# A change to a kernel

A Trainium2 kernel in raw Bass. Each change is traced through the code before it is run; then its result is given, and at the end why.

## The inputs

From the reference program:

~~~python
D_MODEL = 2048
BATCH = 1
SEQ = 256
DEPTH = 1
EPS = 1e-6
Q_BLOCK = 128
NEG = -1e30
MLA_HEADS = 8
MLA_Q_RANK = 512
MLA_KV_RANK = 256
MLA_NOPE = 128
MLA_ROPE = 64
MLA_V = 128
ROPE_THETA = 10000.0
NSA_HEADS = 16
NSA_KV_GROUPS = 2
NSA_HPG = NSA_HEADS // NSA_KV_GROUPS
NSA_DK = 64
NSA_DV = 64
CMP_LEN = 32
CMP_STRIDE = 16
CMP_HIDDEN = 256
SEL_LEN = 64
SEL_TOPK = 16
WINDOW = 512
FORCE_BONUS = 1e4
NSA_KV_WIDTH = NSA_KV_GROUPS * (NSA_DK + NSA_DV)
MIX_WIDTH = MLA_HEADS * MLA_V + NSA_HEADS * NSA_DV
MLP_HIDDEN = 4 * D_MODEL
IN_SIZES = (MLA_Q_RANK, MLA_KV_RANK, MLA_ROPE, NSA_HEADS * NSA_DK,
            NSA_KV_WIDTH, NSA_KV_WIDTH, NSA_KV_WIDTH, 3 * NSA_HEADS)
IN_WIDTH = sum(IN_SIZES)
kernel_name = "hybrid_mla_nsa_block"
_drawn_inputs = setup_inputs
def setup_inputs(seed: int = 0) -> dict:
    key = jax.random.key(seed)
    ks = jax.random.split(key, 24)
    f32 = jnp.float32
    def w(k, shape, fan_in):
        return jax.random.normal(k, shape, f32) * (fan_in ** -0.5)
    def gain(k, shape):
        return 1.0 + 0.02 * jax.random.normal(k, shape, f32)
    L = DEPTH
    return {
        "x": jax.random.normal(ks[0], (BATCH, SEQ, D_MODEL), f32),
        "positions": jnp.broadcast_to(jnp.arange(SEQ, dtype=jnp.int32), (BATCH, SEQ)),
        "attn_norm_w": gain(ks[1], (L, D_MODEL)),
        "w_in": w(ks[2], (L, D_MODEL, IN_WIDTH), D_MODEL),
        "mla_q_norm_w": gain(ks[3], (L, MLA_Q_RANK)),
        "mla_w_uq": w(ks[4], (L, MLA_Q_RANK, MLA_HEADS * (MLA_NOPE + MLA_ROPE)), MLA_Q_RANK),
        "mla_kv_norm_w": gain(ks[5], (L, MLA_KV_RANK)),
        "mla_w_ukv": w(ks[6], (L, MLA_KV_RANK, MLA_HEADS * (MLA_NOPE + MLA_V)), MLA_KV_RANK),
        "cmp_pos_k": 0.1 * jax.random.normal(ks[7], (L, CMP_LEN, NSA_DK), f32),
        "cmp_pos_v": 0.1 * jax.random.normal(ks[8], (L, CMP_LEN, NSA_DV), f32),
        "cmp_w1_k": w(ks[9], (L, CMP_LEN * NSA_DK, CMP_HIDDEN), CMP_LEN * NSA_DK),
        "cmp_w2_k": w(ks[10], (L, CMP_HIDDEN, NSA_DK), CMP_HIDDEN),
        "cmp_w1_v": w(ks[11], (L, CMP_LEN * NSA_DV, CMP_HIDDEN), CMP_LEN * NSA_DV),
        "cmp_w2_v": w(ks[12], (L, CMP_HIDDEN, NSA_DV), CMP_HIDDEN),
        "mla_out_norm_w": gain(ks[13], (L, MLA_HEADS * MLA_V)),
        "nsa_out_norm_w": gain(ks[14], (L, NSA_HEADS * NSA_DV)),
        "w_o": w(ks[15], (L, MIX_WIDTH, D_MODEL), MIX_WIDTH),
        "mlp_norm_w": gain(ks[16], (L, D_MODEL)),
        "w_up": w(ks[17], (L, D_MODEL, MLP_HIDDEN), D_MODEL),
        "w_down": w(ks[18], (L, MLP_HIDDEN, D_MODEL), MLP_HIDDEN),
        "final_norm_w": gain(ks[19], (D_MODEL,)),
    }
def setup_inputs(seed=0):
    import zlib
    import numpy as np
    out = dict(_drawn_inputs(seed))
    spreads = {}
    factors = {'mla_q_norm_w': 5.986,
     'mla_kv_norm_w': 3.747,
     'cmp_pos_k': 8.0,
     'mla_out_norm_w': 5.162,
     'nsa_out_norm_w': 5.519,
     'mlp_norm_w': 3.818,
     'final_norm_w': 2.929}
    for name, (base, spread) in spreads.items():
        noise = np.random.default_rng([zlib.crc32(name.encode()), seed]).standard_normal(out[name].shape)
        drawn = base * np.exp(spread * noise) if base else spread * noise
        out[name] = __import__('jax').numpy.asarray(drawn.astype(out[name].dtype))
    for name, factor in factors.items():
        out[name] = (out[name] * factor).astype(out[name].dtype)
    return out
~~~

## The kernel

This version passes the check below. Parts that the changes do not touch are left out, as marked.

~~~python
from contextlib import ExitStack
import numpy as np
import concourse.bass as bass
from concourse import mybir
F32 = mybir.dt.float32
F32R = mybir.dt.float32r
I32 = mybir.dt.int32
ALU = mybir.AluOpType
ACT = mybir.ActivationFunctionType
AX = mybir.AxisListType
P = 128
T, D = 256, 2048
TT = T // P
KT = D // P
EPS = 1e-6
# ... lines 16 to 21 left out
HID = 4 * D
# ... lines 23 to 56 left out
LASTSTEP = {s[1]: i for i, s in enumerate(STEPS)}
SUM0 = NMLA + 9
PIECES = {NMLA + 4 + 10 * p: p for p in range(4)}
ROUND = [i for i, s in enumerate(STEPS) if s[0] != "cmp" or i in PIECES or i == SUM0]
TURN = {i: r for r, i in enumerate(ROUND)}
SOFT = {i: n for n, i in enumerate([i for i, s in enumerate(STEPS) if s[0] != "cmp"])}
# ... lines 63 to 86 left out
for _c in range(WO_M, WO_N + 4):
    for _n, _part in enumerate((0, 2, 1, 3)):
# ... lines 89 to 101 left out
def build(nc, a, out):
    with ExitStack() as ctx:
# ... lines 104 to 109 left out
        X_AT = (nc.sbuf_base + 31) // 32 * 32
# ... lines 111 to 124 left out
        sink, kd, e = seq(Y_AT, ("sink", [P, D], F32), ("kd", [P, 8, TT, 2, DK], F32))
# ... lines 126 to 140 left out
        ident, wcols, ones, r1, r1q, rc, rm, rn, ssq, root_w, A_AT = seq(
            F_AT, ("ident", [P, P], F32), ("wcols", [P, NPRM], F32), ("ones", [P, 1], F32), ("r1", [P, TT], F32),
            ("r1q", [P, TT], F32), ("rc", [P, 4], F32), ("rm", [P, TT], F32), ("rn", [P, TT], F32),
            ("ssq", [P, 16], F32), ("root_w", [P, 4], F32))
# ... lines 145 to 177 left out
        x_sb, _ = seq(C_END, ("x_sb", [P, TT, D], F32))
        h_sb, e = seq(Q_AT, ("h_sb", [P, TT, D], F32))
        assert e <= R_AT
        sink2, e = seq(C_END, ("sink2", [P, D], F32))
        assert e <= Q_AT
        acc, hid, e = seq(A_AT, ("acc", [P, TT, D], F32), ("hid", [P, 8, T], F32))
        assert e <= M_AT, (e, M_AT)
        fw, hidZ, e = seq(X_AT, ("fw", [P, D], F32), ("hidZ", [P, 2, 8, T], F32R))
        assert e <= Y_AT
        ps = ctx.enter_context(nc.psum_tensor("ps", [P, 8, 512], F32))
        flat = ps[:, :, :].rearrange("p b n -> p (b n)")
        def bank(b, n=512, p0=0, p1=P):
            return ps[p0:p1, b, 0:n]
        def pairs(ap):
            return ap.rearrange("p (k t) -> p k t", k=2)
        def sems(*names):
            return [ctx.enter_context(nc.semaphore(n)) for n in names]
        x_in = sems("x_in0", "x_in1", "x_in2", "x_in3")
        x_first, = sems("x_first")
        raw_in = sems(*[f"raw_in{n}" for n in range(RAW)])
        prm0_in, prm_in, cst_in, w2_in, h_in, fw_in, stored = sems("prm0_in", "prm_in", "cst_in", "w2_in", "h_in", "fw_in", "stored")
        hi_done, half_hi, lo_done, w_used, w_half = sems("hi_done", "half_hi", "lo_done", "w_used", "w_half")
        first_done, head_in, head_hi, head_lo = sems("first_done", "head_in", "head_hi", "head_lo")
        next_in, = sems("next_in")
        act_free, dve_free = sems("act_free", "dve_free")
        pool_c, dve_c = sems("pool_c", "dve_c")
        consts, warm, tables, prm_t, wcols_ok = sems("consts", "warm", "tables", "prm_t", "wcols_ok")
        xt_t, xt_hi, xt_lo, ct_t, ct_hi, ct_lo = sems("xt_t", "xt_hi", "xt_lo", "ct_t", "ct_hi", "ct_lo")
        ssq_ok, rs_ok, ang_ok, sin_ok = sems("ssq_ok", "rs_ok", "ang_ok", "sin_ok")
        c_norm, kpe_ok, qpe_out, qpr_ok, qn_out, kn_out, v_out = sems(
            "c_norm", "kpe_ok", "qpe_out", "qpr_ok", "qn_out", "kn_out", "v_out")
        kv_t, kv_out, qp_t, qp_out, blk_f, blk_hi, blk_ok = sems(
            "kv_t", "kv_out", "qp_t", "qp_out", "blk_f", "blk_hi", "blk_ok")
        v_zero, v_pad, half_ok = sems("v_zero", "v_pad", "half_ok")
        qn_lo, kh_ok, kn_lo, kp_lo, qs_hi, qs_lo = sems("qn_lo", "kh_ok", "kn_lo", "kp_lo", "qs_hi", "qs_lo")
        kd_ok, gexp, gate_ok, q_in, q_hi, q_lo, k_hi, rbc_ok, rr_t, rr_ok = sems(
            "kd_ok", "gexp", "gate_ok", "q_in", "q_hi", "q_lo", "k_hi", "rbc_ok", "rr_t", "rr_ok")
        g_sq, g_in, g_th, g_ok, g_t, g_turned, k_t, k_ok = sems(
            "g_sq", "g_in", "g_th", "g_ok", "g_t", "g_turned", "k_t", "k_ok")
        cs_t, cs_in, cs_sub, cs_exp, pc_ok, cb_ok = sems("cs_t", "cs_in", "cs_sub", "cs_exp", "pc_ok", "cb_ok")
        bias_ok, score_t, score_m, exp_ok, prob_ok, pt_t, pt_out, o_t = sems(
            "bias_ok", "score_t", "score_m", "exp_ok", "prob_ok", "pt_t", "pt_out", "o_t")
        y_out, y_sq, y_hi, y_lo, sq_sum, ysum_t, ysum_ok, yr_ok, guessed = sems(
            "y_out", "y_sq", "y_hi", "y_lo", "sq_sum", "ysum_t", "ysum_ok", "yr_ok", "guessed")
# ... lines 222 to 228 stand in the diff
        ukv = a["mla_w_ukv"][0].rearrange("(k p) (h e) -> p k h e", p=P, e=NOPE + MV)
        wo = a["w_o"][0].rearrange("(k p) n -> p k n", p=P)
        up = a["w_up"][0].rearrange("(k p) (g m n) -> p k g m n", p=P, g=G, m=2)
        dn = a["w_down"][0].rearrange("(g k p) n -> p g k n", p=P, g=G)
        cw1 = [a[n][0].rearrange("(k p) n -> p k n", p=P) for n in ("cmp_w1_k", "cmp_w1_v")]
        def chunk(c):
            if c < B_IN:
                return [win[:, 2 * c:2 * c + 2, 0:CW]], (2, CW)
            if c < UQ_PE:
                k = 2 * (c - B_IN)
# ... lines 239 to 268 left out
        o_rows = out[0].rearrange("(t p) d -> t p d", p=P)
# ... lines 270 to 276 left out
        def _(sp):
            sp.dma_start(prm0[:, :], a["attn_norm_w"][0].rearrange("(r p) -> r p", p=P)).then_inc(prm0_in, 16)
            def load_x(q):
                for t in range(TT):
                    part = slice(512 * q if q else 256, 512 * q + 512)
                    sp.dma_start(x_sb[:, t, part], x_rows[t][:, part]).then_inc(x_in[q], 16)
            for c in range(LOOP0):
                if c >= RAW:
                    sp.wait_ge(lo_done, c - RAW + 1)
                src, (b, w) = chunk(c)
                dst = raw[:, raw_slot(c), 0:b * w].rearrange("p (b w) -> p b w", b=b)
                if c < 2:
                    for k, landed in enumerate(((head_in, next_in)[c], raw_in[raw_slot(c)])):
                        sp.dma_start(dst[:, k, :], src[0][:, k, :]).then_inc(landed, 16)
                elif len(src) == 1:
                    sp.dma_start(dst, src[0]).then_inc(raw_in[raw_slot(c)], 16)
                else:
                    for k, piece in enumerate(src):
                        sp.dma_start(dst[:, k, :].rearrange("p (h e) -> p h e", h=piece.shape[1]), piece)\
# ... lines 296 to 298 left out
                if c == RAW - 1:
                    for src, row, n in TABLE:
                        sp.dma_start(prm[row - KT:row - KT + n, :], src).then_inc(prm_in, 16)
                    sp.dma_start(posi[:, :], a["positions"].rearrange("b (t p) -> p (b t)", p=P),
                                  allow_slow_non_contiguous=True).then_inc(cst_in, 16)
                    sp.dma_start(invf[:, :], a["inv_freq"].rearrange("(o d) -> o d", o=1).broadcast_to((P, HALF))).then_inc(cst_in, 16)
                    for twice in range(2):
                        sp.dma_start(w2k[:, :, twice, :], a["cmp_w2_k"][0].rearrange("(k p) n -> p k n", p=P)).then_inc(w2_in, 16)
                    sp.dma_start(w2v[:, :, :], a["cmp_w2_v"][0].rearrange("(k p) n -> p k n", p=P)).then_inc(w2_in, 16)
                if c == WO_M + 4:
                    sp.wait_ge(y_lo, MH)
                    for t in range(TT):
                        sp.dma_start(h_sb[:, t, :], x_rows[t]).then_inc(h_in, 16)
            with sp.Fori(1, G) as g:
                for j in range(GC):
                    sp.wait_ge(lo_done, LOOP0 - GC + j - RAW + 1 + GC * g)
# ... lines 315 to 317 left out
                        src = up[:, 4 * k:4 * k + 4, bass.ds(g, 1), half, :].rearrange("p a g n -> p a (g n)")
                    else:
                        k, n = 2 * k, half
                        src = dn[:, bass.ds(g - 1, 1), k:k + 2, 1024 * n:1024 * n + 1024].rearrange("p g a n -> p (g a) n")
                    sp.dma_start(dst, src).then_inc(raw_in[j % RAW], 16)
            for j in range(8):
                k, n = 2 * (j % 4), j // 4
                sp.wait_ge(lo_done, LOOP0 + GC * (G - 1) + j - RAW + 1)
                sp.dma_start(raw[:, j % RAW, :].rearrange("p (a n) -> p a n", a=2),
                             dn[:, G - 1, k:k + 2, 1024 * n:1024 * n + 1024]).then_inc(raw_in[j % RAW], 16)
            sp.wait_ge(w_used, LOOP0 + GC * (G - 1))
# ... lines 329 to 340 stand in the diff
        def _(pool):
            chain = [0]
            def link(ins):
                chain[0] += 1
                ins.then_inc(pool_c, 1)
                pool.wait_ge(pool_c, chain[0])
            link(pool.memset(ident[:, :], 0.0))
            link(pool.affine_select(out=ident[:, :], in_=ident[:, :], compare_op=ALU.not_equal, fill=1.0, base=0,
                                    pattern=[[-1, P]], channel_multiplier=1))
            pool.memset(ones[:, :], 1.0).then_inc(consts, 1)
            link(pool.memset(kc2[:, :, :, :].bitcast(F32), 0.0))
# ... lines 352 to 356 left out
            link(pool.tensor_tensor(dist[:, :], dist[:, :], mask[:, :], ALU.add))
# ... lines 358 to 361 left out
            pool.tensor_tensor(cdist[:, :, :], cdist[:, :, :], cm, ALU.add).then_inc(tables, 1)
            pool.wait_ge(tables, 1)
            def improve(y, square, w):
                for _ in range(3):
                    link(pool.tensor_tensor(w, y, y, ALU.mult))
                    link(pool.tensor_tensor(w, w, square, ALU.mult))
                    link(pool.tensor_scalar(w, w, -0.5, 1.5, ALU.mult, ALU.add))
                    link(pool.tensor_tensor(y, y, w, ALU.mult))
            pool.wait_ge(guessed, 1)
            improve(r1[:, :], ssq[:, 0:2], root_w[:, 0:2])
            pool.tensor_scalar(r1q[:, :], r1[:, :], -NSA_SCALE, None, ALU.mult).then_inc(rs_ok, 1)
            pool.wait_ge(guessed, 2)
            improve(rc[:, :], ssq[:, 2:6], root_w[:, :])
            pool.tensor_copy(root_w[:, :], rc[:, :]).then_inc(rs_ok, 1)
            def rotate(src, dst, heads, t):
# ... lines 377 to 385 left out
                return pool.tensor_tensor(y[:, :, 1, :], u, v, ALU.add)
# ... lines 387 to 392 left out
            for i, off in enumerate((0, 128, 64, 192, 256, 384, 512, 640)):
# ... lines 394 to 401 left out
            def sum_squares(u):
# ... lines 403 to 407 left out
                else:
                    pool.wait_ge(sq_sum, u)
                    pool.tensor_tensor(s, s, sq[:, u % 2, :], ALU.add).then_inc(sq_sum, 1)
            def root_of_sums(part, dst):
                pool.wait_ge(guessed, 3 + part)
                improve(dst, ssq[:, 6 + 2 * part:8 + 2 * part], root_w[:, 0:2])
# ... lines 414 to 430 left out
                    for e in range(2):
                        m = pool.memset(vpad[:, :, :, 2 * DK * e:2 * DK * e + DK], 0.0)
                    m.then_inc(v_zero, 1)
                for u in range(16):
                    if LASTSTEP[u] + LAG + 1 == i:
                        sum_squares(u)
                if i == LASTSTEP[MH] + LAG + 2:
                    root_of_sums(0, rm[:, :])
            pool.wait_ge(lo_done, MLP0 + 4)
            pool.memset(acc[:, :, :], 0.0).then_inc(acc0, 1)
            pool.wait_ge(fw_in, 16)
# ... lines 442 to 452 stand in the diff
        def sums_ready(eng, t, group, last):
            if t == 0:
                eng.wait_ge(first_done, group + 1)
            else:
                eng.wait_ge(w_used, last + 1)
        @block.scalar
        def _(act):
            for t in range(TT):
                act.dma_start(x_sb[:, t, 0:256], x_rows[t][:, 0:256]).then_inc(x_first, 16)
            act.wait_ge(consts, 1)
            act.activation(sink[:, 0:1], ones[:, :], ACT.Copy).then_inc(warm, 1)
# ... lines 464 to 477 left out
            def x_hi(k):
                act.wait_ge(xt_t, k + 1)
                act.activation(xT[:, 0, k, :], bank(4 + k % 4, T), ACT.Copy, scale=wcols[:, k:k + 1]).then_inc(xt_hi, 1)
            def c_hi(k):
                act.wait_ge(ct_t, k + 1)
                act.activation(cT[:, 0, k, :], bank(k % 4, T), ACT.Copy,
                               scale=wcols[:, PRM["c"] + k:PRM["c"] + k + 1]).then_inc(ct_hi, 1)
            def head_split_hi(c, b):
                act.wait_ge(raw_in[raw_slot(c)] if b else (head_in, next_in)[c], 16)
                part = slice(CW * b, CW * b + CW)
# ... lines 488 to 493 left out
            for c in range(2, 8):
# ... lines 495 to 497 left out
                if c in (5, 6):
# ... lines 499 to 504 left out
                    act.activation(sink[:, :], x_sb[:, t, :], ACT.Square, accum_out=ssq[:, t:t + 1]).then_inc(ssq_ok, 1)
# ... lines 506 to 510 left out
            for t in range(TT):
                sums_ready(act, t, 0, B_IN - 1)
                act.activation(c_sb[:, t, :], flat[:, 1024 * t:1024 * t + CW], ACT.Copy, scale=r1[:, t:t + 1]).then_inc(act_free, 1)
            n = 2
            for t in range(TT):
                act.wait_ge(act_free, t + 1)
                for i, (lo, hi) in enumerate(((0, QR), (QR, QR + KVR))):
                    act.wait_ge(ssq_ok, n)
                    n += 1
                    act.activation(sink[:, lo:hi], c_sb[:, t, lo:hi], ACT.Square,
                                   accum_out=ssq[:, 2 + 2 * i + t:3 + 2 * i + t]).then_inc(ssq_ok, 1)
# ... lines 522 to 530 left out
            for t in range(TT):
                sums_ready(act, t, 1, UQ_PE - 1)
                act.activation(kv_sb[:, t, :], flat[:, 2048 + 1024 * t:2048 + 1024 * t + BW], ACT.Copy,
                               scale=r1[:, t:t + 1]).then_inc(act_free, 1)
# ... lines 535 to 539 left out
            for t in range(TT):
                act.activation(qpe[:, t, :], bank(t), ACT.Copy, scale=-MLA_SCALE).then_inc(qpe_out, 1)
            split_hi(19)
            for i, b0 in ((0, 2), (1, 4)):
                act.wait_ge(w_used, UQ_NOPE + i + 1)
                for j in range(2):
                    act.activation(qh[:, 4 * i + 2 * j:4 * i + 2 * j + 2, :], pairs(bank(b0 + j)), ACT.Copy,
                                   scale=-MLA_SCALE).then_inc(qn_out, 1)
                if i:
                    for j in range(2):
                        act.wait_ge(kv_t, 1 + j)
                        src = pairs(bank(6 + j))
# ... lines 552 to 555 left out
            for j in range(4):
                act.activation(knT[:, 2 * j:2 * j + 2, :], pairs(bank(j)), ACT.Copy).then_inc(kn_out, 1)
# ... lines 558 to 560 left out
            def slot(i):
                j = i - LAG
                if 0 <= j < len(STEPS):
# ... lines 564 to 567 left out
                    act.activation(probT[0:r, j % 2, 0:w], bank(6, w, 0, r), ACT.Copy).then_inc(pt_out, 1)
                j = i - LAG - 1
                if j >= 0 and LASTSTEP[STEPS[j][1]] == j:
# ... lines 571 to 577 left out
                    act.activation(ysb[:, u % 2, :], bank(7, T), ACT.Copy).then_inc(y_out, 1)
# ... lines 579 to 593 left out
            for kind, i in PLAN:
# ... lines 595 to 598 left out
                elif i == "keys":
                    for j in range(2):
                        act.wait_ge(kv_t, j + 3)
                        act.activation(k2h[:, 2 * j:2 * j + 2, :], pairs(bank(j)), ACT.Copy).then_inc(k_hi, 1)
                elif i == "rope":
                    for j in range(2):
                        act.wait_ge(qp_t, j + 1)
                        for e in range(2):
                            r = slice(64 * e, 64 * e + 64)
                            m = act.activation(qs[r, 2 * j:2 * j + 2, e, :], pairs(bank(2 + j, 512, 64 * e, 64 * e + 64)), ACT.Copy)
# ... lines 609 to 613 left out
                elif i == "rotary_k":
                    act.wait_ge(qp_t, 3)
                    act.activation(kpT[:, :], bank(6, T), ACT.Copy).then_inc(qp_out, 1)
# ... lines 617 to 621 left out
                elif i == "norm_n":
                    act.activation(rc[:, 3:4], ones[:, :], ACT.Sqrt).then_inc(sqrt_table, 1)
                    act.wait_ge(ysum_ok, 2)
                    act.activation(rn[:, :], ssq[:, 8:10], ACT.Sqrt).then_inc(root_n, 1)
# ... lines 626 to 631 left out
                elif kind == "c":
                    act.wait_ge(q_in, i + 1)
                    high, full = queries(i)
                    for e in range(2):
                        r = slice(64 * e, 64 * e + 64)
                        act.activation(high[r, e, :, :], full[r, :, :], ACT.Copy).then_inc(q_hi, 1)
            def turned_hi(k):
                act.wait_ge(ht_t, k + 1)
                act.activation(xT[:, 0, k, :], bank(4 + k % 4, T), ACT.Copy,
# ... lines 641 to 654 left out
            for c in range(MLP0 + 1, LOOP0):
# ... lines 656 to 659 left out
                if c in (MLP0 + 3, MLP0 + 4):
                    t = c - MLP0 - 3
                    act.wait_ge(ssq_ok, 6 + t)
                    act.activation(sink2[:, :], h_sb[:, t, :], ACT.Square, accum_out=ssq[:, 10 + t:11 + t]).then_inc(ssq_ok, 1)
# ... lines 664 to 690 left out
            def square_sum(t, c0, c1, into, n):
                if n:
                    act.wait_ge(fsq, n)
                act.activation(sink2[:, 0:c1 - c0], h_sb[:, t, c0:c1], ACT.Square, accum_out=ssq[:, into:into + 1]).then_inc(fsq, 1)
# ... lines 695 to 698 left out
            for t in range(TT):
                act.wait_ge(added, t + 1)
                square_sum(t, 0, 1024, 12 + 2 * t, t)
            def square_root(t, last, before):
                act.wait_ge(fsq, before)
                act.wait_ge(rest_ok, t + 1)
                act.activation(rm[:, t:t + 1], ssq[:, last:last + 1], ACT.Sqrt, scale=1.0 / D, bias=ssq[:, 12 + 2 * t:13 + 2 * t])\
                    .then_inc(sqrt_ok, 1)
            act.wait_ge(last_in, 1)
            square_sum(0, 1024, D, 13, 2)
            square_root(0, 13, 3)
            act.wait_ge(root0, 1)
            act.wait_ge(weighted, 1)
            act.activation(h_sb[:, 0, 0:1024], h_sb[:, 0, 0:1024], ACT.Copy, scale=rc[:, 0:1]).then_inc(normed0, 1)
# ... lines 713 to 720 stand in the diff
                part = slice(512 * q, 512 * q + 512)
                act.activation(h_sb[:, 1, part], h_sb[:, 1, part], ACT.Copy, scale=rc[:, 1:2]).then_inc(normed0, 1)
            act.wait_ge(normed0, 3)
            act.dma_start(o_rows[1][:, 512:1024], h_sb[:, 1, 512:1024]).then_inc(stored, 16)
        @block.vector
        def _(dve):
            chain = [0]
            def link(ins):
                chain[0] += 1
                ins.then_inc(dve_c, 1)
                dve.wait_ge(dve_c, chain[0])
            def low(dst, src, high, scale=None):
                if scale is None:
                    return dve.tensor_tensor(dst, src, high.bitcast(F32), ALU.subtract)
                return dve.scalar_tensor_tensor(out=dst, in0=src, scalar=scale, in1=high.bitcast(F32), op0=ALU.mult, op1=ALU.subtract)
# ... lines 736 to 747 left out
            def guess(y, square):
                yi = y.bitcast(I32)
                link(dve.tensor_scalar(yi, square.bitcast(I32), 1, None, ALU.logical_shift_right))
                return dve.tensor_scalar(yi, yi, -1.0, float(0x5F3759DF), ALU.mult, ALU.add)
            def x_lo(k):
                dve.wait_ge(xt_hi, k + 1)
                low(xT[:, 1, k, :], bank(4 + k % 4, T), xT[:, 0, k, :], wcols[:, k:k + 1]).then_inc(xt_lo, 1)
            def c_lo(k):
                dve.wait_ge(ct_hi, k + 1)
                low(cT[:, 1, k, :], bank(k % 4, T), cT[:, 0, k, :], wcols[:, PRM["c"] + k:PRM["c"] + k + 1]).then_inc(ct_lo, 1)
            dve.wait_ge(prm_t, 1)
            dve.tensor_copy(wcols[:, 0:KT], bank(7, KT)).then_inc(wcols_ok, 1)
            dve.wait_ge(wcols_ok, 1)
            for c in range(2):
                for b in range(2):
                    x_lo(2 * c + b)
                    dve.wait_ge(hi_done if b else head_hi, c + 1)
                    part = slice(CW * b, CW * b + CW)
                    low(w_lo[:, split_slot(c), part], raw[:, raw_slot(c), part], w_hi[:, split_slot(c), part])\
                        .then_inc(lo_done if b else head_lo, 1)
            for c in range(2, 8):
# ... lines 769 to 771 left out
                if c == 7:
                    dve.wait_ge(ssq_ok, 2)
                    link(dve.tensor_scalar(ssq[:, 0:2], ssq[:, 0:2], 1.0 / D, EPS, ALU.mult, ALU.add))
                    guess(r1[:, :], ssq[:, 0:2]).then_inc(guessed, 1)
# ... lines 776 to 781 left out
            for v, quarter in ((0, 0.0), (1, 0.25)):
                m = dve.tensor_scalar(angk[:, v, :], angs[:, v, :], 1.0 / TWO_PI, quarter, ALU.mult, ALU.add)
            link(m)
            link(dve.tensor_scalar(angk[:, :, :], angk[:, :, :], MAGIC, None, ALU.add))
            link(dve.tensor_scalar(angk[:, :, :], angk[:, :, :], -MAGIC, None, ALU.add))
            for c in (C1, C2, C3):
                link(dve.scalar_tensor_tensor(out=angs[:, :, :], in0=angk[:, :, :], scalar=-c, in1=angs[:, :, :],
                                              op0=ALU.mult, op1=ALU.add))
            link(dve.tensor_scalar(angs[:, 1, :], angs[:, 1, :], float(np.pi / 2), None, ALU.add))
            dve.tensor_scalar(angs[:, :, :], angs[:, :, :], PI_IN, -PI_IN, ALU.min, ALU.max).then_inc(ang_ok, 1)
            dve.wait_ge(prm_t, 2)
            dve.tensor_copy(wcols[:, KT:NPRM], bank(4, NPRM - KT)).then_inc(wcols_ok, 1)
# ... lines 794 to 797 left out
            link(dve.tensor_scalar(ssq[:, 2:4], ssq[:, 2:4], 1.0 / QR, EPS, ALU.mult, ALU.add))
            link(dve.tensor_scalar(ssq[:, 4:6], ssq[:, 4:6], 1.0 / KVR, EPS, ALU.mult, ALU.add))
            guess(rc[:, :], ssq[:, 2:6]).then_inc(guessed, 1)
            for c in range(10, 18):
                split_lo(c)
                if c == 11:
                    dve.wait_ge(rs_ok, 2)
                    for t in range(TT):
                        dve.tensor_scalar(c_sb[:, t, 0:QR], c_sb[:, t, 0:QR], rc[:, t:t + 1], None, ALU.mult)
                        m = dve.tensor_scalar(c_sb[:, t, QR:QR + KVR], c_sb[:, t, QR:QR + KVR], rc[:, 2 + t:3 + t], None, ALU.mult)
# ... lines 808 to 815 left out
            link(dve.tensor_scalar(gates[:, :, :], gates[:, :, :], 1.0, None, ALU.add))
# ... lines 817 to 825 left out
            def query_low(j):
                dve.wait_ge(qn_out, j + 1)
                low(qnL[:, 2 * j:2 * j + 2, :], pairs(bank(2 + j)), qh[:, 2 * j:2 * j + 2, :], -MLA_SCALE).then_inc(qn_lo, 1)
# ... lines 829 to 834 left out
            for y in range(2):
                for g in range(NG):
                    for half in range(2):
                        src = kcT[:, 2 * y + g, 16 * half:16 * half + 16 * NC].rearrange("p (n k two) -> p k n two", n=NC, two=2)[:, :, :, 0]
                        o = PRM["posk"] + 16 * y + 8 * half
                        m = dve.tensor_tensor(blkf[:, y, 8 * half:8 * half + 8, NC * g:NC * g + NC], src,
                                              wcols[:, o:o + 8].unsqueeze(2).broadcast_to((P, 8, NC)), ALU.add)
# ... lines 842 to 847 left out
            dve.tensor_copy(v_sb[:, 0, :], flat[:, 2048:3072]).then_inc(v_out, 1)
            STEP_OF = {n: i for i, n in SOFT.items()}
            def piece(p):
                return pc[:, 2 * p:2 * p + 2, :, :, :].rearrange("p i t e n -> p (i t e) n"), slice(4 * TT * p, 4 * TT * p + 4 * TT)
            def piece_in(p, b):
# ... lines 853 to 856 left out
                link(dve.tensor_tensor(rows, part[:, :, 1, 0:NC], cbias[:, 2 * p:2 * p + 2, :, :, :].rearrange("p i t e n -> p (i t e) n"), ALU.add))
                dve.tensor_tensor(rows, part[:, :, 0, 0:NC], rows, ALU.add).then_inc(cs_in, 1)
# ... lines 859 to 861 left out
            def piece_weights(p):
                rows, cm = piece(p)
                dve.wait_ge(cs_exp, p + 1)
                link(dve.tensor_reduce(cden[:, cm], rows, AX.X, ALU.add))
# ... lines 866 to 868 left out
            def slot(i):
                if i in SOFT:
# ... lines 871 to 882 left out
                    for q, (x, y) in enumerate(((0, P), (P, SEEN))):
                        m = dve.tensor_tensor_reduce(prob[:, n % (LAG + 1), x:y], ps[:, 4 + TURN[i] % 2, x:y], bias[:, x:y], 1.0, 3e38,
                                                     ALU.add, ALU.min, nmax[:, n, q:q + 1])
# ... lines 886 to 908 left out
            def mean_square(part, dst):
                dve.wait_ge(ysum_t, part + 1)
                square = ssq[:, 6 + 2 * part:8 + 2 * part]
                sums = ps[:, 7, 256:258] if part else ps[:, 4 + TURN[SUM0] % 2, 0:TT]
                dve.tensor_scalar(square, sums, 1.0 / (MH * MV), EPS, ALU.mult, ALU.add).then_inc(ysum_ok, 1)
# ... lines 914 to 923 left out
                dve.scalar_tensor_tensor(out=y, in0=w, scalar=1.5, in1=y, op0=ALU.add, op1=ALU.mult).then_inc(yr_ok, 1)
            def add_attention(part, n, t, group, last):
# ... lines 926 to 931 left out
                o = h_sb[:, t, 1024 * n:1024 * n + 1024]
                dve.scalar_tensor_tensor(out=o, in0=flat[:, 1024 * t:1024 * t + 1024], scalar=r[:, t:t + 1], in1=o,
                                         op0=ALU.mult, op1=ALU.add).then_inc(dve_free, 1)
            def scale_queries(part):
# ... lines 936 to 938 left out
                dve.tensor_tensor(queries(part)[1], pairs(bank(part)), rrow[:, :].unsqueeze(1).broadcast_to((P, 2, T)), ALU.mult).then_inc(q_in, 1)
            for kind, i in PLAN:
# ... lines 941 to 944 left out
                elif i == "keys":
                    for j in range(2):
                        dve.wait_ge(k_hi, j + 1)
                        low(k2l[:, 2 * j:2 * j + 2, :], pairs(bank(j)), k2h[:, 2 * j:2 * j + 2, :]).then_inc(kv_out, 1)
                elif i == "gelu":
                    u = ps[0:2 * NC, 4:6, 0:CMP_HID]
                    dve.wait_ge(g_sq, 1)
                    link(dve.tensor_scalar(h1b[:, :, :], h1a[:, :, :], 0.044715, 1.0, ALU.mult, ALU.add))
                    dve.tensor_tensor(h1b[:, :, :], u, h1b[:, :, :], ALU.mult).then_inc(g_in, 1)
                    dve.wait_ge(g_th, 1)
                    dve.scalar_tensor_tensor(out=h1a[:, :, :], in0=h1c[:, :, :], scalar=1.0, in1=u, op0=ALU.add,
                                             op1=ALU.mult).then_inc(g_ok, 1)
                elif i == "turn":
                    dve.wait_ge(g_t, 1)
                    dve.tensor_scalar(h1T[:, :, :].rearrange("p k n -> p (k n)"), bank(6, 4 * 2 * NC), 0.5, None, ALU.mult)
                    dve.tensor_scalar(h1V[:, :, :, :], ps[:, 6, 4 * NC:8 * NC].rearrange("p (k n) -> p k n", n=NC).unsqueeze(2)
                                      .broadcast_to((P, 4, 2, NC)), 0.5, None, ALU.mult).then_inc(g_turned, 1)
                elif i == "project":
# ... lines 963 to 967 left out
                    dve.tensor_reduce(of_half, ident[0:2 * NC, 0:2 * NC].rearrange("p (e n) -> p e n", e=2), AX.X, ALU.add).then_inc(half_ok, 1)
# ... lines 969 to 973 left out
                elif i == "values":
                    dve.tensor_copy(v_sb[:, 1, :], flat[:, 3072:4096]).then_inc(v_out, 1)
                elif i == "rope":
                    for j in range(2):
                        dve.wait_ge(qs_hi, j + 1)
                        for e in range(2):
                            r, other = slice(64 * e, 64 * e + 64), slice(64 - 64 * e, 128 - 64 * e)
                            m = low(qs[other, 2 * j:2 * j + 2, e, :], pairs(bank(2 + j, 512, 64 * e, 64 * e + 64)), qs[r, 2 * j:2 * j + 2, e, :])
# ... lines 982 to 985 left out
                elif i == "rotary_k":
                    dve.wait_ge(qp_out, 1)
                    low(kpl[:, :], bank(6, T), kpT[:, :]).then_inc(kp_lo, 1)
                elif i == "rows":
                    dve.wait_ge(rr_t, 1)
                    dve.tensor_copy(rrow[:, :], bank(7, T)).then_inc(rr_ok, 1)
# ... lines 992 to 995 left out
                elif kind == "c":
                    if i < 2:
                        scale_queries(i)
                    high, full = queries(i)
                    for e in range(2):
                        r, other = slice(64 * e, 64 * e + 64), slice(64 - 64 * e, 128 - 64 * e)
                        dve.wait_ge(q_hi, 2 * i + e + 1)
                        low(high[other, e, :, :], full[r, :, :], high[r, e, :, :]).then_inc(q_lo, 1)
# ... lines 1004 to 1008 left out
            def turned_lo(k):
                dve.wait_ge(ht_hi, k + 1)
                low(xT[:, 1, k, :], bank(4 + k % 4, T), xT[:, 0, k, :], wcols[:, PRM["mlp"] + k:PRM["mlp"] + k + 1]).then_inc(ht_lo, 1)
# ... lines 1012 to 1018 left out
            def hidden_lo(pair, done):
                dve.wait_ge(hd_hi, done + 1)
                low(hidT[:, 1, 2 * pair:2 * pair + 2, :], hid[:, 2 * pair:2 * pair + 2, :], hidT[:, 0, 2 * pair:2 * pair + 2, :])\
                    .then_inc(hd_lo, 1)
            def add_down(n, group, last, before):
                for t in range(TT):
                    sums_ready(dve, t, group, last)
                    dve.wait_ge(dve_free, before + 2 * n + t + 1)
                    o = acc[:, t, 1024 * n:1024 * n + 1024]
                    c0 = 2048 + 1024 * t
                    dve.tensor_tensor(o, flat[:, c0:c0 + 1024], o, ALU.add).then_inc(dve_free, 1)
            def add_up(half, b, n, late=False):
                dve.wait_ge(up_half, n)
                o = hid[:, 4 * half:4 * half + 4, :]
                m = dve.tensor_tensor(o, ps[:, b:b + 4, T:2 * T], o, ALU.add)
# ... lines 1034 to 1050 left out
            link(dve.tensor_scalar(r1q[:, :], ssq[:, 10:12], 1.0 / D, EPS, ALU.mult, ALU.add))
            link(dve.reciprocal(r1[:, :], r1q[:, :]))
# ... lines 1053 to 1079 left out
            def last_down(n, group, last):
                for t in range(TT):
                    sums_ready(dve, t, group, last)
                    o = h_sb[:, t, 1024 * n:1024 * n + 1024]
                    c0 = 2048 * n + 1024 * t
                    dve.scalar_tensor_tensor(out=o, in0=flat[:, c0:c0 + 1024], scalar=r1[:, t:t + 1], in1=o,
                                             op0=ALU.mult, op1=ALU.add).then_inc(added, 1)
            dve.wait_ge(dve_free, 4 * G + 4)
            for t in range(TT):
                dve.scalar_tensor_tensor(out=h_sb[:, t, :], in0=acc[:, t, :], scalar=r1[:, t:t + 1], in1=h_sb[:, t, :],
                                         op0=ALU.mult, op1=ALU.add).then_inc(merged, 1)
# ... lines 1091 to 1098 left out
            def last_add(t, c0, c1):
                o = h_sb[:, t, c0:c1]
                b0 = 2048 + 1024 * t - 1024
                dve.scalar_tensor_tensor(out=o, in0=flat[:, b0 + c0:b0 + c1], scalar=r1[:, t:t + 1], in1=o,
                                         op0=ALU.mult, op1=ALU.add).then_inc(last_in, 1)
            def root(t, part, rest, done):
                y, w, minus, mean = rc[:, t:t + 1], rc[:, 2 + t:3 + t], root_w[:, t:t + 1], root_w[:, 2 + t:3 + t]
                link(dve.scalar_tensor_tensor(out=mean, in0=part, scalar=1.0 / D, in1=rest, op0=ALU.mult, op1=ALU.add))
                link(dve.tensor_scalar(minus, mean, -0.5, None, ALU.mult))
                dve.wait_ge(sqrt_ok, t + 1)
                link(dve.reciprocal(y, rm[:, t:t + 1]))
                link(dve.scalar_tensor_tensor(out=w, in0=y, scalar=minus, in1=y, op0=ALU.mult, op1=ALU.mult))
                dve.scalar_tensor_tensor(out=y, in0=w, scalar=1.5, in1=y, op0=ALU.add, op1=ALU.mult).then_inc(done, 1)
            def last_norm(t, c0, c1):
                o = h_sb[:, t, c0:c1]
                dve.scalar_tensor_tensor(out=o, in0=o, scalar=rc[:, t:t + 1], in1=fw[:, c0:c1],
# ... lines 1115 to 1120 stand in the diff
            dve.wait_ge(fsq, 3)
# ... lines 1122 to 1142 stand in the diff
                blocks, width = shape
                cols = [(n, min(width, n + 512)) for n in range(0, width, 512)]
                for outer in range(TT if by_tile else blocks):
                    for inner in range(blocks if by_tile else TT):
                        b, t = (inner, outer) if by_tile else (outer, inner)
                        if only not in (None, TT * b + t):
                            continue
                        if start and b == 0 and free is not None:
                            free(t)
                        first, last = start and b == 0, stop and b == blocks - 1
                        for n0, n1 in cols:
                            o = flat[:, base[t] + n0:base[t] + n1]
                            w = slice(b * width + n0, b * width + n1)
                            pe.matmul(o, stationary(0, b, t), w_hi[:, slot, w], start=first, stop=False)
                            pe.matmul(o, stationary(0, b, t), w_lo[:, slot, w], start=False, stop=False)
                        for n0, n1 in cols:
                            o = flat[:, base[t] + n0:base[t] + n1]
                            m = pe.matmul(o, stationary(1, b, t), w_hi[:, slot, b * width + n0:b * width + n1], start=False, stop=last)
# ... lines 1161 to 1166 left out
            LOW, HIGH = (0, 1024), (2048, 3072)
# ... lines 1168 to 1195 left out
            def keep_warm(n):
                for _ in range(n):
                    pe.transpose(bank(3, P), ident[:, :], ident[:, :])
# ... lines 1199 to 1201 left out
            pe.transpose(bank(7, KT), prm0[:, :], ident[0:KT, 0:KT]).then_inc(prm_t, 1)
# ... lines 1203 to 1206 left out
            def head_products(c, b, part, w_part):
                for t in range(TT):
                    for n0, n1 in ((0, 512), (512, CW)):
                        m = pe.matmul(flat[:, LOW[t] + n0:LOW[t] + n1], of_x(part, 2 * c + b, t),
                                      w_part[:, split_slot(c), CW * b + n0:CW * b + n1],
# ... lines 1212 to 1226 left out
            for c in range(1, 8):
# ... lines 1228 to 1233 left out
                if c == 6:
                    pe.wait_ge(xt_lo, KT)
                    pe.wait_ge(prm_in, 16 * len(TABLE))
                    pe.transpose(bank(4, NPRM - KT), prm[:, :], ident[0:NPRM - KT, 0:NPRM - KT]).then_inc(prm_t, 1)
            pe.wait_ge(wcols_ok, 2)
            for c in range(8):
                stream(B_IN + c, of_x, 2 * c, HIGH, c == 0, c == 7)
# ... lines 1241 to 1247 left out
            def heads(c, banks, nheads, k0, nk):
                pe.wait_ge(lo_done, c + 1)
                width = chunk(c)[1][1]
                s = split_slot(c)
                for h in range(nheads):
                    o = ps[:, banks[h // 2], T * (h % 2):T * (h % 2) + T]
                    for b in range(nk):
                        w = slice(b * width + P * h, b * width + P * h + P)
# ... lines 1256 to 1261 left out
            for b in range(4):
                for t in range(TT):
                    o = bank(t)
                    w = slice(512 * b, 512 * b + 512)
# ... lines 1266 to 1289 left out
            for b in range(2):
                for t, col in ((0, 2048), (1, 3072)):
                    for n in range(2):
                        o = flat[:, col + 512 * n:col + 512 * n + 512]
                        w = slice(1024 * b + 512 * n, 1024 * b + 512 * n + 512)
# ... lines 1295 to 1348 left out
            def slot(i):
# ... lines 1350 to 1366 left out
                if 0 <= j < len(STEPS):
# ... lines 1368 to 1374 left out
                    if kind == "cmp":
                        m = pe.matmul(bank(7, T), vcmp[:, h // 8, :], p[0:2 * NC, 0:T], start=False, stop=True)
                    else:
                        o = bank(7, T)
# ... lines 1379 to 1391 left out
            def q_products(c, only):
                pe.wait_ge(lo_done, c + 1)
                part, half, s = A_IN.index(c) // 2, A_IN.index(c) % 2, split_slot(c)
                for quarter in range(4):
# ... lines 1396 to 1399 left out
                    for b in range(quarter // 2 * 4, quarter // 2 * 4 + 4):
                        k = 8 * half + b
                        w = slice(256 * b + P * f, 256 * b + P * f + P)
# ... lines 1403 to 1411 left out
            for kind, i in PLAN:
# ... lines 1413 to 1420 left out
                elif kind == "w":
# ... lines 1422 to 1427 left out
                    for b in range(8):
                        k = 8 * half + b
                        w = slice(CMP_HID * b, CMP_HID * b + CMP_HID)
# ... lines 1431 to 1495 left out
            def turn_h(k):
                if k >= 4:
                    pe.wait_ge(ht_lo, k - 3)
                for t in range(TT):
                    m = pe.transpose(ps[:, 4 + k % 4, P * t:P * t + P], h_sb[:, t, P * k:P * k + P], ident[:, :])
# ... lines 1501 to 1536 left out
            with pe.Fori(1, G) as g:
                for j in range(GC):
# ... lines 1539 to 1545 left out
                    else:
                        if j == 4:
                            pe.wait_ge(up_high, 1)
                        if j < 8:
                            pe.wait_ge(hd_lo, 4 * g - 7 + j)
                        before = 4 * g + (3 if j < 8 else 5)
                        stream_loop(j, g, of_hidden, 2 * (j % 4), HIGH, j % 4 == 0, j % 4 == 3, lambda t: pe.wait_ge(dve_free, before + t))
            def of_last(part, k, t):
                return hidZ[:, part, k, P * t:P * t + P]
            for j in range(4):
                if j == 0:
                    pe.wait_ge(up_ok, 2 * G - 1)
                pe.wait_ge(hd_lo, 4 * G - 3 + j)
# ... lines 1559 to 1582 stand in the diff
        "nsa_out_norm_w", "w_o", "mlp_norm_w", "w_up", "w_down", "final_norm_w"]
def kernel(**inputs):
    import concourse.bacc as bacc
    from concourse.bass_utils import run_bass_kernel_spmd
    nc = bacc.Bacc("TRN2", target_bir_lowering=False, num_devices=1)
    freq = (1.0 / (np.float32(10000.0) ** (np.arange(0, ROPE, 2, dtype=np.float32) / np.float32(ROPE)))).astype(np.float32)
    arrays, args = {}, {}
    for name in _INS + ["inv_freq"]:
        v = freq if name == "inv_freq" else np.ascontiguousarray(inputs[name])
        arrays[f"in_{name}"] = v
        args[name] = nc.dram_tensor(f"in_{name}", v.shape, mybir.dt.from_np(v.dtype), kind="ExternalInput").ap()
    out = nc.dram_tensor("out", (1, T, D), F32, kind="ExternalOutput").ap()
# ... lines 1595 to 1597 left out
~~~

## The check

Each version is built for the chip and then run in the instruction-level simulator with its race detector on. The run must end, and the outputs must be finite and agree with the reference within bounds. A version can fail by a data race, a semaphore race, a deadlock, NaN or inf, wrong values, a read of memory that it has not written, or a refusal by the build. The simulator fills memory that was never written with NaN and refuses most reads of bytes that still belong to an earlier tile.

## Change 1, to the kernel above

~~~diff
--- before.py
+++ after.py
@@ -222,7 +222,7 @@
         up_half, up_ok, up_high, hid_ok, acc0, merged, added, weighted, normed0, normed1, fsq, root_ok = sems(
             "up_half", "up_ok", "up_high", "hid_ok", "acc0", "merged", "added", "weighted", "normed0", "normed1", "fsq", "root_ok")
         ht_t, ht_hi, ht_lo, hd_hi, hd_lo = sems("ht_t", "ht_hi", "ht_lo", "hd_hi", "hd_lo")
-        last_t, last_in, last_w, root0, root1 = sems("last_t", "last_in", "last_w", "root0", "root1")
+        last_t, last_in, weighted0, root0, root1 = sems("last_t", "last_in", "weighted0", "root0", "root1")
         rest_ok, sqrt_ok, sqrt_table, root_n = sems("rest_ok", "sqrt_ok", "sqrt_table", "root_n")
         win = a["w_in"][0].rearrange("(k p) n -> p k n", p=P)
         uq = a["mla_w_uq"][0].rearrange("(k p) (h e) -> p k h e", p=P, e=NOPE + ROPE)
@@ -329,12 +329,11 @@
             sp.dma_start(fw[:, :], a["final_norm_w"].rearrange("(o d) -> o d", o=1).broadcast_to((P, D))).then_inc(fw_in, 16)
             sp.wait_ge(normed0, 1)
             sp.dma_start(o_rows[0][:, 0:1024], h_sb[:, 0, 0:1024]).then_inc(stored, 16)
-            sp.wait_ge(last_w, 1)
             sp.wait_ge(normed1, 1)
-            sp.dma_start(o_rows[0][:, 1024:D], h_sb[:, 0, 1024:D]).then_inc(stored, 16)
-            for q, (done, count) in enumerate(((normed0, 2), (normed1, 2), (normed1, 3))):
+            sp.dma_start(o_rows[0][:, 1024:D], acc[:, 0, 1024:D]).then_inc(stored, 16)
+            for q, (done, count) in enumerate(((normed1, 2), (normed0, 2), (normed1, 3))):
                 sp.wait_ge(done, count)
-                part = (slice(0, 512), slice(1024, 1536), slice(1536, D))[q]
+                part = (slice(1024, 1280), slice(0, 512), slice(1280, D))[q]
                 sp.dma_start(o_rows[1][:, part], h_sb[:, 1, part]).then_inc(stored, 16)
             sp.wait_ge(stored, 16 * 6)
         @block.gpsimd
@@ -442,11 +441,6 @@
             for t in range(TT):
                 pool.wait_ge(fsq, t + 1)
                 pool.tensor_tensor(h_sb[:, t, 0:1024], h_sb[:, t, 0:1024], fw[:, 0:1024], ALU.mult).then_inc(weighted, 1)
-            third = h_sb[:, 0, 1024:1536]
-            pool.wait_ge(fsq, 3)
-            link(pool.tensor_tensor(third, third, fw[:, 1024:1536], ALU.mult))
-            pool.wait_ge(root0, 1)
-            pool.tensor_scalar(third, third, rc[:, 0:1], None, ALU.mult).then_inc(last_w, 1)
         def queries(part):
             high = (q2a, q2b)[part // 2][:, :, 2 * (part % 2):2 * (part % 2) + 2, :]
             return high, qfa[:, :, :] if part < 2 else qfb[:, part % 2, :, :]
@@ -713,8 +707,10 @@
             act.wait_ge(last_in, 2)
             square_sum(1, 1024, 1536, 15, 3)
             act.wait_ge(last_in, 3)
-            square_sum(1, 1536, D, 10, 4)
-            square_root(1, 10, 5)
+            square_sum(1, 1536, 1792, 10, 4)
+            act.wait_ge(last_in, 4)
+            square_sum(1, 1792, D, 11, 5)
+            square_root(1, 11, 6)
             act.wait_ge(root1, 1)
             act.wait_ge(weighted, 2)
             for q in range(2):
@@ -1115,6 +1111,9 @@
                                          op0=ALU.mult, op1=ALU.mult).then_inc(normed1, 1)
             dve.wait_ge(first_done, 8 + 2 * (G - 1) + 1)
             last_add(0, 1024, D)
+            dve.wait_ge(fw_in, 16)
+            dve.wait_ge(last_in, 1)
+            dve.tensor_tensor(acc[:, 0, 1024:D], h_sb[:, 0, 1024:D], fw[:, 1024:D], ALU.mult).then_inc(weighted0, 1)
             dve.wait_ge(fsq, 2)
             dve.tensor_scalar(ssq[:, 12:13], ssq[:, 12:13], 1.0 / D, EPS, ALU.mult, ALU.add).then_inc(rest_ok, 1)
             dve.wait_ge(rest_ok, 1)
@@ -1122,21 +1121,26 @@
             root(0, ssq[:, 13:14], ssq[:, 12:13], root0)
             dve.wait_ge(last_t, 1)
             last_add(1, 1024, 1536)
-            dve.wait_ge(fw_in, 16)
             dve.wait_ge(root0, 1)
+            dve.wait_ge(weighted0, 1)
+            dve.tensor_scalar(acc[:, 0, 1024:D], acc[:, 0, 1024:D], rc[:, 0:1], None, ALU.mult).then_inc(normed1, 1)
+            link(dve.tensor_scalar(ssq[:, 14:15], ssq[:, 14:15], 1.0 / D, EPS, ALU.mult, ALU.add))
             dve.wait_ge(last_t, 2)
-            last_add(1, 1536, D)
-            link(dve.tensor_scalar(ssq[:, 14:15], ssq[:, 14:15], 1.0 / D, EPS, ALU.mult, ALU.add))
-            last_norm(0, 1536, D)
+            last_add(1, 1536, 1792)
+            dve.wait_ge(last_t, 3)
+            last_add(1, 1792, D)
             dve.wait_ge(fsq, 4)
-            dve.scalar_tensor_tensor(out=ssq[:, 14:15], in0=ssq[:, 15:16], scalar=1.0 / D, in1=ssq[:, 14:15],
+            link(dve.scalar_tensor_tensor(out=ssq[:, 14:15], in0=ssq[:, 15:16], scalar=1.0 / D, in1=ssq[:, 14:15],
+                                          op0=ALU.mult, op1=ALU.add))
+            dve.wait_ge(fsq, 5)
+            dve.scalar_tensor_tensor(out=ssq[:, 14:15], in0=ssq[:, 10:11], scalar=1.0 / D, in1=ssq[:, 14:15],
                                      op0=ALU.mult, op1=ALU.add).then_inc(rest_ok, 1)
             dve.wait_ge(rest_ok, 2)
-            dve.wait_ge(fsq, 5)
-            root(1, ssq[:, 10:11], ssq[:, 14:15], root1)
+            dve.wait_ge(fsq, 6)
+            root(1, ssq[:, 11:12], ssq[:, 14:15], root1)
             dve.wait_ge(root1, 1)
-            last_norm(1, 1024, 1536)
-            last_norm(1, 1536, D)
+            last_norm(1, 1024, 1280)
+            last_norm(1, 1280, D)
         @block.tensor
         def _(pe):
             def products(slot, shape, stationary, base, start, stop, free=None, only=None, freed=False, by_tile=False):
@@ -1559,24 +1563,24 @@
                 stream_loop(j, G, of_last, 2 * j, LOW, j == 0, j == 3)
             for j in range(4, 6):
                 stream_loop(j, G, of_last, 2 * (j - 4), HIGH, j == 4, False, lambda t: pe.wait_ge(dve_free, 3 + t + 4 * G))
-            def last_block(t, j, n0):
+            def last_block(t, j, n0, width=512):
                 high, low = (w_hi[:, j % SPLIT, :], w_lo[:, j % SPLIT, :]) if j == 6 else (w_end[:, 0, :], w_end[:, 1, :])
                 for b in range(2):
                     k = 2 * (j - 4) + b
-                    o = flat[:, HIGH[t] + n0:HIGH[t] + n0 + 512]
-                    w = slice(1024 * b + n0, 1024 * b + n0 + 512)
+                    o = flat[:, HIGH[t] + n0:HIGH[t] + n0 + width]
+                    w = slice(1024 * b + n0, 1024 * b + n0 + width)
                     pe.matmul(o, of_last(0, k, t), high[:, w], start=False, stop=False)
                     pe.matmul(o, of_last(0, k, t), low[:, w], start=False, stop=False)
-                    m = pe.matmul(o, of_last(1, k, t), high[:, w], start=False, stop=j == 7 and b == 1)
+                    m = pe.matmul(o, of_last(1, k, t), high[:, w], start=False, stop=j == 7 and b == 1 and n0 + width in (512, 1024))
                 return m
             for j in (6, 7):
                 pe.wait_ge(lo_done, LOOP0 - GC + j + 1 + GC * G)
                 for n0 in (0, 512):
                     m = last_block(0, j, n0)
             m.then_inc(first_done, 1)
-            for n0 in (0, 512):
+            for n0, width in ((0, 512), (512, 256), (768, 256)):
                 for j in (6, 7):
-                    m = last_block(1, j, n0)
+                    m = last_block(1, j, n0, width)
                 m.then_inc(last_t, 1)
 _INS = ["x", "positions", "attn_norm_w", "w_in", "mla_q_norm_w", "mla_w_uq", "mla_kv_norm_w", "mla_w_ukv",
         "cmp_pos_k", "cmp_pos_v", "cmp_w1_k", "cmp_w2_k", "cmp_w1_v", "cmp_w2_v", "mla_out_norm_w",
~~~

### Trace

1. The diff, in order.
   - Semaphores: `last_w` becomes `weighted0`.
   - SP: the wait on `last_w` goes. Row 0's second half is stored from `acc[:, 0, 1024:D]`. Row 1's slices become 1024:1280 on `normed1` 2, 0:512 on `normed0` 2 and 1280:2048 on `normed1` 3.
   - Pool: the block on `third` goes, with its waits on `fsq` 3 and `root0`.
   - ACT: the square sums of row 1 become 1024:1536 into ssq 15, 1536:1792 into ssq 10 and 1792:2048 into ssq 11. The root reads ssq 11 after `fsq` 6.
   - DVE, first hunk: waits on `fw_in` and `last_in`, then a multiply into `acc`.
   - DVE, second hunk: in-place scale of `acc`, last adds of 256 columns, two folds into ssq 14, and norms of 1024:1280 and 1280:2048.
   - PE: `last_block` takes a width. Tile 1 runs as (0,512), (512,256), (768,256), with three `last_t` increments and a changed stop flag.

2. Are the stores of SP complete, and do their waits name the right bytes? `normed1` goes to 1 by the `acc` scale, to 2 by `last_norm(1, 1024, 1280)` and to 3 by `last_norm(1, 1280, D)`. All three are DVE instructions, whose queue the Trainium skill gives as strict FIFO. `normed0` goes to 1 for row 0's first half, then to 2 and 3 for the quarters of row 1, all on ACT. Row 0 is covered by 0:1024 and 1024:2048. Row 1 is covered by 1024:1280, 0:512 and 1280:2048, plus ACT's 512:1024. That makes six stores, 96 in `stored`, which matches `sp.wait_ge(stored, 16 * 6)`.

3. Does the removed Pool block leave a wait without its increment? `last_w` was awaited only by the removed SP line. `weighted` still reaches 2 through the loop over `t`, and ACT waits for 1 and 2. `root0` is still awaited by ACT and DVE. Nothing is left dangling in the printed lines.

4. Who else holds `acc[:, 0, 1024:D]`? The last printed reader is the DVE `merged` instruction, `in0=acc[:, t, :]`. The new write is on the same engine, many instructions later, and behind `first_done` and `last_in` 1. Its inputs are `h_sb[:, 0, 1024:D]`, completed by `dve.wait_ge(last_in, 1)`, and `fw`, completed by `dve.wait_ge(fw_in, 16)`. ACT's square also only reads that part of `h_sb`. The scale waits for `weighted0` 1 and `root0` 1. The definition of `w_end` is left out, so whether it overlays `acc` cannot be settled from the printed lines.

5. Can the earlier `fw_in` wait close a cycle? SP issues the load of `fw` after `sp.wait_ge(w_used, LOOP0 + GC * (G - 1))`. DVE has by then passed `first_done` for the last group, which itself needs every `lo_done` of the tail. SP waits on nothing that DVE still owes, so no cycle forms here.

6. The counts of `fsq` and `last_in`. The first-half squares give `fsq` 1 and 2, and row 0's second half gives 3. Row 1 gives 4 (ssq 15), 5 (ssq 10) and 6 (ssq 11). `last_in` is 1 for row 0, then 2, 3 and 4 for row 1's three adds. ACT waits 1, 2, 3, 4 in that order. DVE issues the adds for 3 and 4 before its wait on `fsq` 4, so ACT can always reach `fsq` 6. `rest_ok` 2 needs only `fsq` 5, so ACT's `square_root(1, 11, 6)` does not wait on DVE in a circle. No deadlock.

7. The value of the mean for row 1. ssq 14 is scaled by 1/D with EPS added under `link`, then takes ssq 15 / D under `link` after `fsq` 4, then ssq 10 / D after `fsq` 5. `root(1, ssq[:, 11:12], ssq[:, 14:15], root1)` adds the last 256 columns. The columns 0:1024, 1024:1536, 1536:1792 and 1792:2048 sum to 2048. ssq 11's old printed reader is DVE's `r1q` instruction, linked long before `last_in` 4. Values agree, and the operands are ordinary [P,1] and [P,n] SBUF accesses.

8. Does ACT's in-place scaling of row 1 meet the DVE norms? ACT takes 0:1024, DVE takes 1024:1280 and 1280:2048. They are disjoint. `last_norm` starts after `root1`, behind `fsq` 6, so the squares have finished reading.

9. The accumulation of PE's tile 1. `HIGH[1]` is 3072. The trips are:
   - n0=0, width 512: flat 3072:3584, bank 6 whole.
   - n0=512, width 256: flat 3584:3840, bank 7 columns 0:256.
   - n0=768, width 256: flat 3840:4096, bank 7 columns 256:512.

   All have `start=False`, so no written-bit is cleared and each adds to the sums of j=4 and 5. Stop is set for 0+512=512 and 768+256=1024 but not for 512+256=768. The Trainium skill says `last_mm` has no observable effect on hardware, so the sums remain right.

10. Which bank does DVE read at `last_t` 2? `last_add(1, 1536, 1792)` has b0 = 2048 + 1024 - 1024 = 2048. It reads `flat[:, 3584:3840]`, which is bank 7, columns 0:256, on all 128 partitions. `last_t` 2 is raised by the last matmul of (512,256). PE then issues the twelve matmuls of (768,256) (two j, two b, three products) into bank 7, columns 256:512, with no wait between. Is the DVE read ordered against them? The only wait is `dve.wait_ge(last_t, 2)`, which those matmuls come after. PE never waits for `last_in` 3. The bytes are disjoint but the bank and all four quadrants are the same. The Trainium skill states that a TensorE write and a VectorE read in one bank and quadrant at once raise `PSUM_COLLISION`, even at disjoint columns, and says to guard by bank.

11. Is the overlap real in time? At `last_t` 1 DVE does a 512-column add, a 1024-column scale of `acc` and one small instruction. PE meanwhile runs twelve 256-column matmuls before `last_t` 2 and twelve more after it. DVE is likely to be waiting at `last_t` 2 and then reads bank 7 while PE writes it. The old code signalled once per whole bank, bank 6 then bank 7, and had no such overlap. The following add, `last_add(1, 1792, D)`, waits for `last_t` 3 and is clean.

12. Weighing. Counts, stores, the mean and the moved weighting all close. The fault found is the 256-column split of bank 7: `last_add(1, 1536, 1792)` against the matmuls of (768,256), ordered by nothing. A data race of the bank-conflict kind is forecast. The remaining doubt is whether the detector judges by bank or only by bytes, since the bytes are disjoint.

Verdict before the run: it fails with a data race (chance of passing: 30 in 100).

### Result

The version failed with a data race.

~~~text
PsumBankConflict: PSUM bank conflict (core 0): DVE READ(ps) and the earlier PE WRITE(ps) both use PSUM bank 7, partitions 0-31, and nothing orders them: the earlier instruction is PE instruction #5633 and engine DVE is only synchronized with PE instructions through #5621.
Prior Instruction I-6604 :  PE Matmult out=[dt.float32@ps_set+3840:[[4096, 128], [1, 256]]] in=[dt.float32r@w_end_68_set+1792:[[4096, 128], [1, 256]], dt.float32r@hidZ_140_set+3968:[[4096, 128], [1, 128]]] start_tensor_calc=False stop_tensor_calc=True tile_size=(128, 128) tile_position=(0, 0)  update:S[last_t]++1
Current Instruction I-3067 : DVE TensorScalarPtr wait:S[last_t]>=2 out=[dt.float32@h_sb_135_set+3584:[[4096, 128], [1, 256]]] in=[dt.float32@ps_set+3584:[[4096, 128], [1, 256]], dt.float32@r1_78_set+1:[[2, 128], [1, 1]], dt.float32@h_sb_135_set+3584:[[4096, 128], [1, 256]]] op0=AluOpType.mult reverse0=False op1=AluOpType.add reverse1=False apply_transpose=False is_tensor_scalar_addr=False is_scalar_tensor_tensor=True is_tensor_tensor_scan=False negate_second_output=False  update:S[last_in]++1
~~~

## Trying a fix

Step 10 found it: `last_add(1, 1536, 1792)` reads bank 7 after `last_t` 2, PE #5621, unordered against #5633, the twelfth matmul later, at column 3840. The read must follow `last_t` 3. Waiting in DVE keeps both 256-column adds and squares; a PE wait would stall the matmuls.

~~~diff
--- before.py
+++ after.py
@@ -1126,7 +1126,6 @@
             dve.tensor_scalar(acc[:, 0, 1024:D], acc[:, 0, 1024:D], rc[:, 0:1], None, ALU.mult).then_inc(normed1, 1)
             link(dve.tensor_scalar(ssq[:, 14:15], ssq[:, 14:15], 1.0 / D, EPS, ALU.mult, ALU.add))
-            dve.wait_ge(last_t, 2)
+            dve.wait_ge(last_t, 3)
             last_add(1, 1536, 1792)
-            dve.wait_ge(last_t, 3)
             last_add(1, 1792, D)
             dve.wait_ge(fsq, 4)
~~~

`last_t` 3 is raised by PE's final matmul, so both reads of bank 7 follow every write of it. The add at `last_t` 1 reads bank 6 while PE writes only bank 7. PE waits on nothing from DVE there, so no cycle arises, and `last_in` and `fsq` keep their counts. A hidden overlap of `acc` with a left-out buffer remains a small doubt. Chance of passing: 88 in 100.

The patched version passed the check.

The run confirms that reading bank 7 only after `last_t` 3 clears the conflict, and that no further fault shows; the patched version was not run on a chip. The patch cures the fault. It gives up the overlap of the 1536:1792 add with the (768, 256) matmuls, and nothing in the printed lines waits for `last_t` 2 any more.

## Why change 1 failed

The deciding rule is bank and 32-partition quadrant, from the message and from the Trainium skill's PSUM page: a VectorE read must be ordered, before or after, against every TensorE write into the same bank and quadrant. Before the change, the second `last_t` increment came from the final matmul into that bank.

A chip could be harmed too: the skill page measures the collision with status 1004 and wrong data read. The overlap itself was not run on a chip.

The trace in hindsight. The forecast was right, and step 10 decided it.

Step 5 is false in "DVE has by then passed `first_done` for the last group". The `fw` load needs `w_used` at `LOOP0 + GC * (G - 1)` and, through SP's tail loads before it, counts of `lo_done` that `first_done` needs as well, while `first_done` at `8 + 2 * (G - 1) + 1` is raised later, by `m.then_inc(first_done, 1)` after tile 0's last blocks. DVE reaches its `fw_in` wait after that one, and SP's load does not depend on it, so the conclusion of no cycle stands.

The result settles step 12's doubt: for a TensorE write and a VectorE read in PSUM, the detector judges by bank and partitions, not bytes. Step 4 left `w_end` open because its layout is left out; the patched version keeps the same `acc` writes, and the check accepts them.

To carry over. When a change splits one PSUM bank's output into column parts with a semaphore each, check whether the matmuls of the next part still write that bank while DVE reads the finished part. Disjoint columns do not separate them.
